# A change to a kernel

A Trainium2 kernel in raw Bass. Each change is traced through the code before it is run; then its result is given, and at the end why.

## The inputs

From the reference program:

~~~python
D_MODEL = 1024
BATCH = 1
SEQ = 1024
DEPTH = 1
HEAD_DIM = 64
MIX_WIDTH = D_MODEL
A_WIDTH = D_MODEL // 4
A_HEADS = A_WIDTH // HEAD_DIM
A_DK = HEAD_DIM
A_DV = HEAD_DIM
B_WIDTH = D_MODEL // 2
B_BLOCKS = B_WIDTH // HEAD_DIM
B_CONV = 4
LRU_C = 8.0
C_WIDTH = MIX_WIDTH - A_WIDTH - B_WIDTH
C_HEADS = C_WIDTH // HEAD_DIM
C_DV = HEAD_DIM
C_DK = C_DV // 2
C_GATE_RANK = 16
C_GATE_NORM = 16.0
CHUNK = 64
D_FF = 2688
FFN_CONV = 3
EPS = 1e-6
F_FLOOR = 1e-20
IN_SIZES = (A_HEADS * A_DK, A_HEADS * A_DK, A_HEADS * A_DV, A_HEADS * A_DV,
            B_WIDTH, B_WIDTH,
            C_HEADS * C_DK, C_HEADS * C_DK, C_WIDTH, C_WIDTH, C_GATE_RANK)
IN_SPLITS = tuple(int(s) for s in np.cumsum(IN_SIZES)[:-1])
IN_COLS = int(sum(IN_SIZES))
DEPTH_2 = 2
D_MIX = D_MODEL
DIFF_HEADS = D_MIX // 256
DIFF_QK_DIM = HEAD_DIM
DIFF_V_DIM = 2 * HEAD_DIM
DSA_HEADS = D_MIX // 256
DSA_DIM = HEAD_DIM
IDX_HEADS = D_MIX // 128
IDX_DIM = HEAD_DIM
FOX_HEADS = D_MIX // 256
def setup_inputs(seed=0):
    out = dict(first_inputs(seed))
    for name, value in second_inputs(seed + 1).items():
        if name != "x":
            out[name + "_2"] = value
    return out
def setup_inputs(seed=0):
    import zlib
    import numpy as np
    out = dict(_drawn_inputs(seed))
    spreads = {}
    factors = {'hgrn_norm': 3.836,
     'rg_b_a': 6.26,
     'rg_b_x': 4.231,
     'gla_b_gate': 4.09,
     'gla_norm': 3.833,
     'b_f_2': 64.0,
     'lam_q1_2': 4.803,
     'lam_k1_2': 7.592,
     'lam_q2_2': 3.426,
     'lam_k2_2': 3.443,
     'g_subln_2': 22.646}
    for name, (base, spread) in spreads.items():
        noise = np.random.default_rng([zlib.crc32(name.encode()), seed]).standard_normal(out[name].shape)
        drawn = base * np.exp(spread * noise) if base else spread * noise
        out[name] = jnp.asarray(drawn.astype(out[name].dtype))
    for name, factor in factors.items():
        out[name] = (out[name] * factor).astype(out[name].dtype)
    return out
~~~

## The kernel

This version passes the check below. Parts that the changes do not touch are left out, as marked.

~~~python
import math
from contextlib import ExitStack
import numpy as np
import concourse.bass as bass
from concourse import mybir
FP32 = mybir.dt.float32
BF16 = mybir.dt.bfloat16
INT32 = mybir.dt.int32
ACT = mybir.ActivationFunctionType
ALU = mybir.AluOpType
AX = mybir.AxisListType
P = 128
S = 1024
D = 1024
NT = S // P
KT = D // P
HALF = 512
EPS = 1e-6
LN_EPS = 1e-5
SUBLN_EPS = 1e-5
F_FLOOR = 1e-20
LRU_C = 8.0
NEG = -1e30
# ... lines 24 to 26 left out
ALPHA = (2 * DEPTH_2) ** 0.25
IDX_SCALE = 512 ** -0.5
TOPK = 256
BISECTIONS = 32
QK_SCALE = 64 ** -0.5
LEVELS = [64, 32, 16, 8, 4, 2, 1]
CONST_AT = {}
def _const_columns():
    at = 0
    for name, width in (("ident", P), ("swap", P), ("causal", P), ("pick", 4 * P),
                        ("level", 7 * 64), ("keep", S), ("cos", S), ("sin", S)):
# ... lines 38 to 46 left out
        at, width = CONST_AT[name]
# ... lines 48 to 57 left out
        block = i // b
        level[:, n, :] = (j[:, None] // (2 * b) == block[None, :]) & (j[:, None] % (2 * b) < b)
    put("level", level.reshape(P, -1))
    keep = np.ones(S)
# ... lines 62 to 67 left out
    inv = (np.float32(10000.0) ** (-np.arange(0, 64, 2, dtype=np.float32) / np.float32(64))).astype(np.float32)
    angle = (np.arange(S, dtype=np.float32)[:, None] * inv[None, :]).astype(np.float32)
    cos, sin = np.cos(angle).T, np.sin(angle).T
# ... lines 71 to 74 left out
    def __init__(self, nc, ctx):
        self.nc, self.ctx = nc, ctx
        self.psum = ctx.enter_context(nc.psum_tensor("psum", [P, 8, HALF], FP32))
        self.sems, self.sem_ctx = [], ctx.enter_context(ExitStack())
    def sem(self, name):
        s = self.sem_ctx.enter_context(self.nc.semaphore(name))
        self.sems.append(s)
        return s
# ... lines 83 to 85 left out
            def _(sp):
                for sem in self.sems:
                    sp.sem_clear(sem)
        self.sem_ctx.close()
        self.sems = []
    def pair(self, n):
        return self.psum[:, 2 * n:2 * n + 2, :].rearrange("p b n -> p (b n)")
class Own:
    def __init__(self, eng, sem):
        self.eng, self.sem, self.n = eng, sem, 0
    def __call__(self, instruction):
        instruction.then_inc(self.sem, 1)
        self.n += 1
        return self.n
    def wait(self, n=None):
        self.eng.wait_ge(self.sem, self.n if n is None else n)
    def then(self, instruction):
        self(instruction)
        self.wait()
def sbuf(nc, stack, name, shape, dtype=FP32):
    return stack.enter_context(nc.sbuf_tensor(name, shape, dtype))[(slice(None),) * len(shape)]
def bcast(row_ap):
    return row_ap.partition_broadcast(P)
def norm_stage(kit, tag, X, XT, ident, gain, bias=None, eps=EPS, keep=False):
    nc = kit.nc
    layer = bias is not None
    gain_in, squares, stats, root, rows, turned, copied, dve_own = (
        kit.sem(f"{tag}_{n}") for n in ("gain_in", "squares", "stats", "root", "rows", "turned", "copied",
                                        "dve_own"))
    with ExitStack() as mem:
        G = sbuf(nc, mem, f"{tag}_G", [P, D])
        B = sbuf(nc, mem, f"{tag}_B", [P, D]) if layer else None
        H = None if keep else sbuf(nc, mem, f"{tag}_H", [P, 2, D])
        junk = sbuf(nc, mem, f"{tag}_junk", [P, D])
        sums = sbuf(nc, mem, f"{tag}_sums", [P, NT])
        bn = sbuf(nc, mem, f"{tag}_bn", [P, NT, 2, 6])
        mv = sbuf(nc, mem, f"{tag}_mv", [P, NT, 2])
        eps_col = sbuf(nc, mem, f"{tag}_eps", [P, 1])
        dev = sbuf(nc, mem, f"{tag}_dev", [P, NT])
        inv = sbuf(nc, mem, f"{tag}_inv", [P, NT])
        with nc.Block() as block:
            @block.sync
            def _(sp):
                sp.dma_start(G[:, :], bcast(gain)).then_inc(gain_in, 16)
                if layer:
                    sp.dma_start(B[:, :], bcast(bias)).then_inc(gain_in, 16)
# ... lines 132 to 148 left out
            def _(dve):
# ... lines 150 to 160 left out
                for t in range(NT):
                    out = X[:, t, :] if keep else H[:, t % 2, :]
                    if not keep and t >= 2:
                        dve.wait_ge(turned, t - 1)
                    if layer:
# ... lines 166 to 168 left out
                        dve.tensor_tensor(out, out, B[:, :], ALU.add).then_inc(rows, 1)
                    else:
                        dve.scalar_tensor_tensor(out, X[:, t, :], inv[:, t:t + 1], G[:, :],
                                                 ALU.mult, ALU.mult).then_inc(rows, 1)
            @block.tensor
            def _(pe):
                for t in range(NT):
                    src = X[:, t, :] if keep else H[:, t % 2, :]
                    pe.wait_ge(rows, t + 1)
                    if t >= 2:
                        pe.wait_ge(copied, t - 1)
                    for k in range(KT):
                        last = pe.transpose(kit.pair(t % 2)[:, k * P:(k + 1) * P],
# ... lines 182 to 190 stand in the diff
    products, taken_act, taken_dve, act_own, dve_own, scaled, swapped = (
        kit.sem(f"{tag}_{n}") for n in ("products", "taken_act", "taken_dve", "act_own", "dve_own",
                                        "scaled", "swapped"))
    last_use = {}
# ... lines 195 to 200 stand in the diff
    with ExitStack() as mem:
        W = sbuf(nc, mem, f"{tag}_W", [P, slots, 1024]) if place is None else place
        if rope:
            cos, sin, swap = rope
            rot = sbuf(nc, mem, f"{tag}_rot", [P, 2, S]) if rot_place is None else rot_place
            straight = sbuf(nc, mem, f"{tag}_straight", [P, 2, S])
        with nc.Block() as block:
            def wait_taken(eng, u):
                if units[u].by == "act":
                    eng.wait_ge(taken_act, by_act.index(u) + 1)
                elif units[u].by == "rope":
                    eng.wait_ge(scaled, ropes.index(u) + 1)
                else:
                    eng.wait_ge(taken_dve, [v for v in by_dve if units[v].by == "dve"].index(u) + 1)
            @block.sync
            def _(sp):
                for i, (src, width) in enumerate(items):
                    if i >= slots:
                        sp.wait_ge(products, last_use[i - slots] + 1)
                    dst = W[:, i % slots, 0:width]
                    if len(src.shape) == 3:
                        dst = dst.rearrange("p (a n) -> p a n", a=src.shape[1])
                    sp.dma_start(dst, src).then_inc(w_in[i % slots], 16)
            @block.tensor
            def _(pe):
# ... lines 226 to 233 left out
                for u, unit in enumerate(units):
# ... lines 235 to 247 left out
                    else:
                        pack = KT // len(unit.items)
                        for c in range(0, unit.width, HALF):
                            e = min(unit.width, c + HALF)
                            for k in range(KT):
                                at = (k % pack) * unit.width
                                last = pe.matmul(out[:, c:e], XT[:, k, unit.t * P:(unit.t + 1) * P],
                                                 W[:, unit.items[k // pack] % slots, at + c:at + e],
                                                 start=k == 0, stop=k == KT - 1)
                    last.then_inc(products, 1)
                    if u - 1 in ropes:
                        swap_halves(ropes.index(u - 1))
                if len(units) - 1 in ropes:
                    swap_halves(len(ropes) - 1)
            @block.scalar
            def _(act):
# ... lines 264 to 274 stand in the diff
                        dve.tensor_tensor(dst, dst, kit.pair(3), ALU.add).then_inc(taken_dve, 1)
                        return
                    for i, tile in enumerate(split):
                        half = slice(64 * i, 64 * i + 64)
                        last = dve.tensor_tensor(tile[half, :], dst[half, :], kit.pair(3)[half, :], ALU.add)
                    last.then_inc(taken_dve, 1)
                for u in by_dve:
                    dve.wait_ge(products, u + 1)
# ... lines 283 to 305 left out
def copy_into(dst, rows=P, scale=1.0):
    width = dst.free_size()
    return lambda act, psum, own: act.activation(dst, psum[0:rows, 0:width], ACT.Copy, scale=scale)
def copy_into_dve(dst):
    width = dst.free_size()
    return lambda dve, psum, own: dve.tensor_copy(dst, psum[:, 0:width])
def rglru_stage(kit, BX, BG, XT, spare, d):
    nc = kit.nc
    NB = 4
    params, blocks, zeroed, ready, conv, gates, sig, decay, root, gelu, own_d, own_a, done = (
        kit.sem(f"lru_{n}") for n in ("params", "blocks", "zeroed", "ready", "conv", "gates", "sig", "decay",
                                      "root", "gelu", "own_d", "own_a", "done"))
    with ExitStack() as mem:
        XC, R = XT[:, 0:NB, :], XT[:, NB:2 * NB, :]
        GI = sbuf(nc, mem, "lru_GI", [P, NB, S])
        TH = sbuf(nc, mem, "lru_TH", [P, NB, S])
        A = BX[:, :, 3:3 + S]
        W = spare.rearrange("p (n j m) -> p n j m", n=2, j=NB)
# ... lines 324 to 339 left out
            def _(pool):
                pool.memset(W[:, :, :, :], 0.0).then_inc(zeroed, 1)
# ... lines 342 to 428 left out
def gate_prep_stage(kit, AF, AK, CLR, LF, spare, d):
    nc = kit.nc
    params, low, made, sg, lns, own_d, own_a, gate = (
        kit.sem(f"gp_{n}") for n in ("params", "low", "made", "sg", "lns", "own_d", "own_a", "gate"))
    with ExitStack() as mem:
        par = sbuf(nc, mem, "gp_par", [P, 3])
        lb = sbuf(nc, mem, "gp_lb", [P, 4])
        UP = sbuf(nc, mem, "gp_UP", [16, P])
# ... lines 437 to 439 left out
            def _(sp):
                with nc.allow_non_contiguous_dma(reason="a few hundred per-channel parameters"):
                    sp.dma_start(par[:, 0:2], d["hgrn_lower_bounds"].rearrange("(j p) -> p j", p=P)
                                 ).then_inc(params, 16)
                    sp.dma_start(par[:, 2:3], d["gla_b_gate"].rearrange("(j p) -> p j", p=P)
                                 ).then_inc(params, 16)
                sp.dma_start(UP[:, :], d["gla_w_gate_up"]).then_inc(params, 16)
            @block.tensor
            def _(pe):
                pe.wait_ge(params, 48)
                for c in range(2):
                    last = pe.matmul(kit.pair(0)[:, c * HALF:(c + 1) * HALF], UP[:, :],
                                     CLR[:, c * HALF:(c + 1) * HALF], start=True, stop=True)
                last.then_inc(low, 1)
# ... lines 454 to 492 left out
def gla_stage(kit, Q, K, LF, VA, VC, O, XT, spare, ident, level, keep):
    nc = kit.nc
    NL = len(LEVELS)
    VOUT = 256
    cums, refs, weights, mixed, state_w, kt_done, kt_taken, scored, placed, out_done, out_taken, \
        upd_done, upd_taken, own_d, own_a, sc0, masks = (
            kit.sem(f"gla_{n}") for n in ("cums", "refs", "weights", "mixed", "state_w", "kt_done", "kt_taken",
                                          "scored", "placed", "out_done", "out_taken", "upd_done", "upd_taken",
                                          "own_d", "own_a", "sc0", "masks"))
    tiles = [(0, 64, 0), (1, 64, 0), (2, 32, 0)]
    units = []
    for g, dk, _ in tiles:
# ... lines 505 to 508 left out
        C = XT[:, NL, :]
# ... lines 510 to 691 left out
def head_norm_stage(kit, tag, O, parts, heads, width, gains, eps, copies, ident, scale=None, silu=True):
    nc = kit.nc
    gain_in, sq, root, gated, sums, rows, turned, copied, own_d = (
        kit.sem(f"{tag}_{n}") for n in ("gain_in", "sq", "root", "gated", "sums", "rows", "turned", "copied",
                                        "own_d"))
    W = heads * width
    with ExitStack() as mem:
        G = sbuf(nc, mem, f"{tag}_G", [P, W])
        SQ = sbuf(nc, mem, f"{tag}_SQ", [P, 2, W])
        ss = sbuf(nc, mem, f"{tag}_ss", [P, NT, heads])
# ... lines 702 to 704 left out
            def _(sp):
                at = 0
                for g, n in gains:
                    sp.dma_start(G[:, at:at + n], bcast(g)).then_inc(gain_in, 16)
                    at += n
# ... lines 710 to 751 left out
            def _(pe):
                for t in range(NT):
                    pe.wait_ge(rows, t + 1)
                    if t >= 2:
                        pe.wait_ge(copied, t - 1)
                    for n, (c, _) in enumerate(copies):
                        last = pe.transpose(kit.pair(t % 2)[:, n * P:(n + 1) * P],
                                            O[:, t, c * P:(c + 1) * P], ident)
                    last.then_inc(turned, 1)
# ... lines 761 to 764 left out
    w_in = [kit.sem(f"{tag}_w_in{s}") for s in range(2)]
    products, added = kit.sem(f"{tag}_products"), kit.sem(f"{tag}_added")
    with ExitStack() as mem:
        W = sbuf(nc, mem, f"{tag}_W", [P, 2, K, chunk])
        with nc.Block() as block:
            @block.sync
            def _(sp):
                for c in range(n_chunks):
                    if c >= 2:
                        sp.wait_ge(products, NT * (c - 1))
                    sp.dma_start(W[:, c % 2, :, :], w_view[:, :, c * chunk:(c + 1) * chunk]
                                 ).then_inc(w_in[c % 2], 16)
# ... lines 777 to 789 left out
            def _(dve):
                for n in range(n_chunks * NT):
                    c, t = divmod(n, NT)
                    dve.wait_ge(products, n + 1)
                    x = X[:, t, c * chunk:(c + 1) * chunk]
                    dve.scalar_tensor_tensor(x, x, alpha, kit.psum[:, n % 8, 0:chunk], ALU.mult, ALU.add
                                             ).then_inc(added, 1)
# ... lines 797 to 799 left out
    w_in = [kit.sem(f"ffn_w_in{s}") for s in range(2 * SLOTS)]
    params, padded, products, gate_out, conv, gelu, prod, own_d = (
        kit.sem(f"ffn_{n}") for n in ("params", "padded", "products", "gate_out", "conv", "gelu", "prod", "own_d"))
    with ExitStack() as mem:
        W = sbuf(nc, mem, "ffn_W", [P, SLOTS, 2, KT * P])
        par = sbuf(nc, mem, "ffn_par", [P, 4, FT])
        G = sbuf(nc, mem, "ffn_G", [P, SLOTS, 2 + S])
# ... lines 807 to 902 left out
def first_block(kit, X, XT, C, d):
    nc = kit.nc
    ident = C("ident")
    tables = ExitStack()
    FIRST = sbuf(nc, tables, "FIRST", [P, ROPE_AT - FIRST_AT])
    level, keep = FIRST[:, 0:7 * 64], FIRST[:, 7 * 64:]
# ... lines 909 to 911 left out
        def _(sp):
            sp.dma_start(FIRST, d["constants"][:, FIRST_AT:ROPE_AT]).then_inc(first_in, 16)
            sp.wait_ge(first_in, 16)
    norm_stage(kit, "mixnorm", X, XT, ident, d["norm_mix"])
    mix = ExitStack()
    with mix:
# ... lines 918 to 921 left out
        Q = sbuf(nc, gla, "Q", [P, 3, S])
        K = sbuf(nc, gla, "K", [P, 3, S])
# ... lines 924 to 926 left out
        BX = sbuf(nc, lru, "BX", [P, 4, 3 + S])
        dst = ([Q[:, 0, :], Q[:, 1, :], AF[:, 0, :], AF[:, 1, :]] + [BX[:, j, 3:3 + S] for j in range(4)]
               + [BG[:, j, :] for j in range(4)] + [Q[:, 2, :], K[:, 2, :]])
        items = [(d["w_in_feat"][m], S) for m in range(14)] + [(d["w_in_lr"], KT * 16)]
        items += [(d["w_in_tok"][k * P:(k + 1) * P, :], 1024) for k in range(KT)]
        units = []
# ... lines 933 to 949 left out
            def _(pool):
                pool.memset(BX[:, :, 0:3], 0.0).then_inc(pad, 1)
        rglru_stage(kit, BX, BG, XT, K[:, 0, :], d)
        lru.close()
        OM = sbuf(nc, gla, "OM", [P, NT, 512])
# ... lines 955 to 973 left out
def keys_at(t):
    return P * t * (t + 1) // 2
KEYS = keys_at(NT)
def index_stage(kit, IQ, IW, IS, AM, causal):
    nc = kit.nc
    scored, bent, added, done, own_d = (kit.sem(f"ix_{n}") for n in ("scored", "bent", "added", "done", "own_d"))
    H = 8
    with ExitStack() as mem:
        R = sbuf(nc, mem, "ix_R", [P, 2, S])
        with nc.Block() as block:
# ... lines 984 to 997 left out
            def _(act):
                for j in range(NT * H):
                    n = P * (j // H + 1)
                    act.wait_ge(scored, j + 1)
                    if j >= 2:
                        act.wait_ge(added, j - 1)
                    act.activation(R[:, j % 2, 0:n], kit.pair(j % 2)[:, 0:n], ACT.Relu).then_inc(bent, 1)
            @block.vector
            def _(dve):
                own = Own(dve, own_d)
                for t in range(NT):
# ... lines 1009 to 1011 left out
                    for h in range(H):
                        j = t * H + h
                        dve.wait_ge(bent, j + 1)
                        if h:
                            dve.wait_ge(added, j)
                            ins = dve.scalar_tensor_tensor(out if h == H - 1 else acc, R[:, j % 2, 0:n],
                                                           IW[:, t, h:h + 1], acc, ALU.mult, ALU.add)
                        else:
                            ins = dve.tensor_scalar(acc, R[:, j % 2, 0:n], IW[:, t, h:h + 1], None, ALU.mult)
                        ins.then_inc(added, 1)
                    dve.wait_ge(added, (t + 1) * H)
# ... lines 1023 to 1085 stand in the diff
        @block.gpsimd
        def _(pool):
            for t in tiles:
                pool.memset(t, 0.0).then_inc(done, 1)
def attend_stage(kit, tag, heads, q, k, v, dv, O, out_at, ident, identb, mask, masked_all, decay=None,
                 minus_lam=None, v_at=lambda h: 0):
    nc = kit.nc
    maps = 2 if minus_lam is not None else 1
    jobs = [(t, h) for t in range(NT) for h in range(heads)]
    J = len(jobs)
# ... lines 1096 to 1101 left out
    scored, greatest, exped, ready, turned, taken_a, taken_v, summed, out, own_d = (
        kit.sem(f"{tag}_{n}") for n in ("scored", "greatest", "exped", "ready", "turned", "taken_a", "taken_v",
                                        "summed", "out", "own_d"))
    def groups_of(j):
        return [g for g, (jj, _, _) in enumerate(groups) if jj == j]
    with ExitStack() as mem:
        PR = sbuf(nc, mem, f"{tag}_PR", [P, RING, maps, S])
# ... lines 1109 to 1115 stand in the diff
                def scores(j):
                    t, h = jobs[j]
                    n = P * (t + 1)
                    for m in range(maps):
                        i = j * maps + m
# ... lines 1121 to 1231 left out
def prepare_stage(kit, l, LAM, IW, VS, FF, identb, causalb, ident, causal, d):
    nc = kit.nc
    params, ff, exps, own_d, own_a = (kit.sem(f"pr_{n}") for n in ("params", "ff", "exps", "own_d", "own_a"))
    with ExitStack() as mem:
# ... lines 1236 to 1240 left out
        ones = sbuf(nc, mem, "pr_ones", [4, S])
        with nc.Block() as block:
            @block.sync
            def _(sp):
                for n, name in enumerate(("lam_q1_2", "lam_q2_2", "lam_k1_2", "lam_k2_2")):
                    sp.dma_start(LV[:, n, :], bcast(d[name][l])).then_inc(params, 16)
                sp.dma_start(init, bcast(d["lam_init"][l])).then_inc(params, 16)
                with nc.allow_non_contiguous_dma(reason="four gate biases"):
                    sp.dma_start(bf, d["b_f_2"][l].rearrange("(p o) -> p o", o=1)).then_inc(params, 16)
            @block.scalar
            def _(act):
                act.wait_ge(params, 96)
                act.activation(E, FF, ACT.Abs, bias=bf).then_inc(own_a, 1)
                act.wait_ge(own_a, 1)
                act.activation(E, E, ACT.Exp, scale=-1.0).then_inc(own_a, 1)
                act.wait_ge(own_a, 2)
                act.activation(E, E, ACT.Ln, bias=1.0).then_inc(exps, 1)
                act.wait_ge(ff, 1)
                act.activation(dots, dots, ACT.Exp).then_inc(exps, 1)
            @block.vector
            def _(dve):
# ... lines 1262 to 1268 left out
                dve.tensor_reduce(dots, LV[:, 0:2, :], AX.X, ALU.add).then_inc(ff, 1)
                dve.wait_ge(exps, 1)
                own.then(dve.tensor_scalar(FF, FF, bf, 0.0, ALU.add, ALU.min))
                own.then(dve.tensor_tensor(FF, FF, E, ALU.subtract))
                own(dve.tensor_tensor_scan(FF, ones, FF, 0.0, ALU.mult, ALU.subtract))
                dve.wait_ge(exps, 2)
                own.then(dve.tensor_tensor(LAM[:, 0:1], dots[:, 1:2], dots[:, 0:1], ALU.subtract))
# ... lines 1276 to 1285 stand in the diff
    w_feat, w_tok = d["w2_feat"][l], d["w2_tok"][l]
    attn = ExitStack()
    with attn:
        identb = sbuf(nc, attn, "identb", [P, P], BF16)
        causalb = sbuf(nc, attn, "causalb", [P, P], BF16)
        early = ExitStack()
        SQ = sbuf(nc, early, "SQ", [P, 4, S])
# ... lines 1293 to 1304 stand in the diff
        units = []
        def take_keys(pair):
            def take(act, psum, own):
# ... lines 1308 to 1324 stand in the diff
                      rot_place=MB[:, 0:4 * S].bitcast(FP32).rearrange("p (a n) -> p a n", a=2))
# ... lines 1326 to 1334 stand in the diff
        attend_stage(kit, "fg", 4, lambda h, m, t: FQ[:, h // 2, t * P:(t + 1) * P],
                     lambda h, m, c, e: FQ[:, 2 + h, c:e],
                     lambda h, b: VS[:, b, 72 + P * (h // 2):200 + P * (h // 2)], 64, OM, 768, ident, identb,
                     lambda t, c, e: causalb, False,
                     v_at=lambda h: 64 * (h % 2),
# ... lines 1340 to 1352 stand in the diff
                     lambda h, m, c, e: DQ[:, 4 + 2 * h + m, c:e],
# ... lines 1354 to 1377 stand in the diff
            def _(sp):
                sp.dma_start(ROPE, d["constants"][:, ROPE_AT:ROPE_AT + 2 * S]).then_inc(tables, 16)
# ... lines 1380 to 1386 stand in the diff
    with ctx:
        kit = Kit(nc, ctx)
        X = sbuf(nc, ctx, "X", [P, NT, D])
        XT = sbuf(nc, ctx, "XT", [P, KT, S])
        CONST = sbuf(nc, ctx, "CONST", [P, FIRST_AT])
        def C(name):
            at, width = CONST_AT[name]
            return CONST[:, at:at + width]
        loaded = kit.sem("loaded")
        with nc.Block() as block:
            @block.sync
            def _(sp):
                sp.dma_start(X[:, :, :], d["x"].rearrange("(t p) n -> p t n", p=P)).then_inc(loaded, 16)
                sp.dma_start(CONST[:, :], d["constants"][:, 0:FIRST_AT]).then_inc(loaded, 16)
                sp.wait_ge(loaded, 32)
        first_block(kit, X, XT, C, d)
        second_block(kit, X, XT, C, d)
        stored = kit.sem("stored")
        with nc.Block() as block:
            @block.sync
            def _(sp):
                sp.dma_start(out.rearrange("(t p) n -> p t n", p=P), X[:, :, :]).then_inc(stored, 16)
                sp.wait_ge(stored, 16)
def _feature_tiles(w):
    k, n = w.shape
    return np.ascontiguousarray(w.reshape(k // P, P, n // P, P).transpose(2, 1, 0, 3)).reshape(n // P, P, k)
# ... lines 1413 to 1415 left out
def layout(inputs):
# ... lines 1417 to 1423 left out
    at = np.cumsum([0, 256, 256, 256, 256, 512, 512, 128, 128, 256, 256, 16])
# ... lines 1425 to 1428 left out
    d["ffn_w_gate"] = _feature_tiles(a["ffn_w_gate"][0])
    d["ffn_w_val"] = _feature_tiles(a["ffn_w_val"][0])
    at = np.cumsum([0, 512, 512, 512, 256, 64, 64, 512, 64, 8, 256, 256, 256, 4, 1024])
    feats, toks, narrow = [], [], []
# ... lines 1433 to 1440 stand in the diff
        d[n + "_2"] = a[n + "_2"]
    init = [0.8 - 0.6 * math.exp(-0.3 * l) for l in range(DEPTH_2)]
    d["lam_init"] = np.array([[i, 1.0 - i] for i in init], np.float32)
    return {n: np.ascontiguousarray(v) for n, v in d.items()}
# ... lines 1445 to 1455 left out
~~~

## The check

Each version is built for the chip and then run in the instruction-level simulator with its race detector on. The run must end, and the outputs must be finite and agree with the reference within bounds. A version can fail by a data race, a semaphore race, a deadlock, NaN or inf, wrong values, a read of memory that it has not written, or a refusal by the build. The simulator fills memory that was never written with NaN and refuses most reads of bytes that still belong to an earlier tile.

## Change 1, to the kernel above

~~~diff
--- before.py
+++ after.py
@@ -182,9 +182,10 @@
                                             src[:, k * P:(k + 1) * P], ident)
                     last.then_inc(turned, 1)
 class Unit:
-    def __init__(self, kind, items, width, by, take, t=0):
+    def __init__(self, kind, items, width, by, take, t=0, store=None):
         self.kind, self.items, self.width, self.by, self.take, self.t = kind, items, width, by, take, t
-def product_stage(kit, tag, XT, items, units, slots=8, rope=None, place=None, rot_place=None):
+        self.store = store
+def product_stage(kit, tag, XT, items, units, slots=8, rope=None, place=None, rot_place=None, beside=None):
     nc = kit.nc
     n_pairs = 3 if rope else 4
     w_in = [kit.sem(f"{tag}_w_in{s}") for s in range(slots)]
@@ -195,6 +196,8 @@
     for u, unit in enumerate(units):
         for i in unit.items:
             last_use[i] = u
+    stores = [u for u, unit in enumerate(units) if unit.store]
+    stored = [kit.sem(f"{tag}_stored{s}") for s in range(2)] if stores else []
     by_act = [u for u, unit in enumerate(units) if unit.by == "act"]
     by_dve = [u for u, unit in enumerate(units) if unit.by != "act"]
     ropes = [u for u, unit in enumerate(units) if unit.by == "rope"]
@@ -264,11 +267,23 @@
                 own = Own(act, act_own)
                 for u in by_act:
                     act.wait_ge(products, u + 1)
+                    if u in stores and stores.index(u) >= 2:
+                        n = stores.index(u)
+                        act.wait_ge(stored[n % 2], 16 * (n // 2))
                     units[u].take(act, kit.pair(u % n_pairs), own).then_inc(taken_act, 1)
+            @block.gpsimd
+            def _(pool):
+                for n, u in enumerate(stores):
+                    pool.wait_ge(taken_act, by_act.index(u) + 1)
+                    pool.dma_start(*units[u].store).then_inc(stored[n % 2], 16)
+                for s, sem in enumerate(stored):
+                    pool.wait_ge(sem, 16 * len(stores[s::2]))
             @block.vector
             def _(dve):
                 own = Own(dve, dve_own)
                 pending = []
+                if beside:
+                    beside(dve)
                 def add_partner(n, dst, split):
                     dve.wait_ge(swapped, n + 1)
                     if split is None:
@@ -1023,63 +1038,58 @@
                     own.then(dve.tensor_reduce(AM[:, t:t + 1], out, AX.X, ALU.max, apply_absolute_value=True))
                     dve.tensor_tensor(out[:, t * P:n], out[:, t * P:n], causal, ALU.add).then_inc(done, 1)
                 dve.wait_ge(done, NT)
-def topk_stage(kit, IS, AM, MB, causal):
+def topk_program(kit, mem, IS, AM, MB, A, B, R, causal):
     nc = kit.nc
     T0 = TOPK // P
     N = NT - T0
     own_d = kit.sem("tk_own_d")
-    with ExitStack() as mem:
-        lo, hi, mid, cnt, left = (sbuf(nc, mem, f"tk_{n}", [P, N]) for n in ("lo", "hi", "mid", "cnt", "left"))
-        ge = sbuf(nc, mem, "tk_ge", [P, 2, N], INT32)
-        A = sbuf(nc, mem, "tk_A", [P, S], BF16)
-        B = sbuf(nc, mem, "tk_B", [P, S], BF16)
-        R = sbuf(nc, mem, "tk_R", [P, S])
-        ones = sbuf(nc, mem, "tk_ones", [P, S], BF16)
-        with nc.Block() as block:
-            @block.vector
-            def _(dve):
-                own = Own(dve, own_d)
-                own(dve.memset(ones, 1.0))
-                own(dve.memset(MB[:, 0:keys_at(T0)], 0.0))
-                own.wait()
-                for t in range(T0):
-                    own(dve.tensor_copy(MB[:, keys_at(t) + t * P:keys_at(t) + (t + 1) * P], causal))
-                own(dve.tensor_scalar(lo, AM[:, T0:NT], -1.0, None, ALU.mult))
-                own(dve.tensor_scalar(hi, AM[:, T0:NT], 1.0 + 2.0 ** -20, 1e-37, ALU.mult, ALU.add))
-                own.wait()
-                for i in range(BISECTIONS):
-                    own.then(dve.tensor_tensor(mid, lo, hi, ALU.add))
-                    own.then(dve.tensor_scalar(mid, mid, 0.5, None, ALU.mult))
-                    for t in range(T0, NT):
-                        n = P * (t + 1)
-                        own(dve.tensor_scalar(A[:, 0:n] if t % 2 else B[:, 0:n], IS[:, keys_at(t):keys_at(t) + n],
-                                              mid[:, t - T0:t - T0 + 1], 0.0, ALU.is_ge, ALU.add,
-                                              accum_out=cnt[:, t - T0:t - T0 + 1]))
-                        if t % 2:
-                            own.wait()
+    lo, hi, mid, cnt, left = (sbuf(nc, mem, f"tk_{n}", [P, N]) for n in ("lo", "hi", "mid", "cnt", "left"))
+    ge = sbuf(nc, mem, "tk_ge", [P, 2, N], INT32)
+    one = sbuf(nc, mem, "tk_one", [P, 1], BF16)
+    def program(dve):
+        own = Own(dve, own_d)
+        own(dve.memset(one, 1.0))
+        own(dve.memset(MB[:, 0:keys_at(T0)], 0.0))
+        own.wait()
+        for t in range(T0):
+            own(dve.tensor_copy(MB[:, keys_at(t) + t * P:keys_at(t) + (t + 1) * P], causal))
+        own(dve.tensor_scalar(lo, AM[:, T0:NT], -1.0, None, ALU.mult))
+        own(dve.tensor_scalar(hi, AM[:, T0:NT], 1.0 + 2.0 ** -20, 1e-37, ALU.mult, ALU.add))
+        own.wait()
+        for i in range(BISECTIONS):
+            own.then(dve.tensor_tensor(mid, lo, hi, ALU.add))
+            own.then(dve.tensor_scalar(mid, mid, 0.5, None, ALU.mult))
+            for t in range(T0, NT):
+                n = P * (t + 1)
+                own(dve.tensor_scalar(A[:, 0:n] if t % 2 else B[:, 0:n], IS[:, keys_at(t):keys_at(t) + n],
+                                      mid[:, t - T0:t - T0 + 1], 0.0, ALU.is_ge, ALU.add,
+                                      accum_out=cnt[:, t - T0:t - T0 + 1]))
+                if t % 2:
                     own.wait()
-                    own(dve.tensor_scalar(ge[:, 0, :], cnt, float(TOPK), None, ALU.is_ge))
-                    own(dve.tensor_scalar(ge[:, 1, :], cnt, float(TOPK), None, ALU.is_lt))
-                    own.wait()
-                    own(dve.copy_predicated(lo, ge[:, 0, :], mid))
-                    own(dve.copy_predicated(hi, ge[:, 1, :], mid))
-                    own.wait()
-                for t in range(T0, NT):
-                    n = P * (t + 1)
-                    m = t - T0
-                    s = IS[:, keys_at(t):keys_at(t) + n]
-                    own(dve.tensor_scalar(A[:, 0:n], s, hi[:, m:m + 1], 0.0, ALU.is_ge, ALU.add,
-                                          accum_out=cnt[:, m:m + 1]))
-                    own(dve.tensor_scalar(B[:, 0:n], s, lo[:, m:m + 1], None, ALU.is_ge))
-                    own.wait()
-                    own(dve.tensor_scalar(left[:, m:m + 1], cnt[:, m:m + 1], -1.0, float(TOPK), ALU.mult, ALU.add))
-                    own.then(dve.tensor_tensor(B[:, 0:n], B[:, 0:n], A[:, 0:n], ALU.subtract))
-                    own.then(dve.tensor_tensor_scan(R[:, 0:n], ones[:, 0:n], B[:, 0:n], 0.0, ALU.mult, ALU.add))
-                    own.then(dve.scalar_tensor_tensor(B[:, 0:n], R[:, 0:n], left[:, m:m + 1], B[:, 0:n],
-                                                      ALU.is_le, ALU.mult))
-                    own.then(dve.tensor_tensor(A[:, 0:n], A[:, 0:n], B[:, 0:n], ALU.add))
-                    own.then(dve.tensor_scalar(MB[:, keys_at(t):keys_at(t) + n], A[:, 0:n], 1.0, -NEG,
-                                               ALU.subtract, ALU.mult))
+            own.wait()
+            own(dve.tensor_scalar(ge[:, 0, :], cnt, float(TOPK), None, ALU.is_ge))
+            own(dve.tensor_scalar(ge[:, 1, :], cnt, float(TOPK), None, ALU.is_lt))
+            own.wait()
+            own(dve.copy_predicated(lo, ge[:, 0, :], mid))
+            own(dve.copy_predicated(hi, ge[:, 1, :], mid))
+            own.wait()
+        for t in range(T0, NT):
+            n = P * (t + 1)
+            m = t - T0
+            s = IS[:, keys_at(t):keys_at(t) + n]
+            own(dve.tensor_scalar(A[:, 0:n], s, hi[:, m:m + 1], 0.0, ALU.is_ge, ALU.add,
+                                  accum_out=cnt[:, m:m + 1]))
+            own(dve.tensor_scalar(B[:, 0:n], s, lo[:, m:m + 1], None, ALU.is_ge))
+            own.wait()
+            own(dve.tensor_scalar(left[:, m:m + 1], cnt[:, m:m + 1], -1.0, float(TOPK), ALU.mult, ALU.add))
+            own.then(dve.tensor_tensor(B[:, 0:n], B[:, 0:n], A[:, 0:n], ALU.subtract))
+            own.then(dve.tensor_tensor_scan(R[:, 0:n], one.to_broadcast([P, n]), B[:, 0:n], 0.0, ALU.mult, ALU.add))
+            own.then(dve.scalar_tensor_tensor(B[:, 0:n], R[:, 0:n], left[:, m:m + 1], B[:, 0:n],
+                                              ALU.is_le, ALU.mult))
+            own.then(dve.tensor_tensor(A[:, 0:n], A[:, 0:n], B[:, 0:n], ALU.add))
+            own.then(dve.tensor_scalar(MB[:, keys_at(t):keys_at(t) + n], A[:, 0:n], 1.0, -NEG,
+                                       ALU.subtract, ALU.mult))
+    return program
 def clear_stage(kit, tag, tiles):
     done = kit.sem(f"{tag}_done")
     with kit.nc.Block() as block:
@@ -1109,7 +1119,7 @@
         PT = sbuf(nc, mem, f"{tag}_PT", [P, 2, NT, P])
         nmax = sbuf(nc, mem, f"{tag}_nmax", [P, J, maps])
         sums = sbuf(nc, mem, f"{tag}_sums", [P, J, maps])
-        inv = sbuf(nc, mem, f"{tag}_inv", [P, J, 3])
+        inv = sbuf(nc, mem, f"{tag}_inv", [P, J, 2 * maps - 1])
         with nc.Block() as block:
             @block.tensor
             def _(pe):
@@ -1276,10 +1286,143 @@
                 own(dve.tensor_tensor(LAM[:, 0:1], LAM[:, 0:1], init[:, 0:1], ALU.subtract))
                 own(dve.tensor_copy(LAM[:, 1:2], init[:, 1:2]))
                 own.wait()
+def finish_stage(kit, tag, O, GATE, w_out, X, XT, g_subln, keep_scale, ln_g, ln_b, ident):
+    nc = kit.nc
+    H = 4
+    gate_in = [kit.sem(f"{tag}_gate_in{s}") for s in range(2)]
+    (w_in, gains, sq, summed, root, inverse, scaled, turned, mixed, products, stats, ln_root, rows, ln_turned,
+     copied, own_d) = (kit.sem(f"{tag}_{n}") for n in (
+         "w_in", "gains", "sq", "summed", "root", "inverse", "scaled", "turned", "mixed", "products", "stats",
+         "ln_root", "rows", "ln_turned", "copied", "own_d"))
+    w_in = [w_in, kit.sem(f"{tag}_w_in_second")]
+    with ExitStack() as mem:
+        W = sbuf(nc, mem, f"{tag}_W", [P, KT, D])
+        GT = sbuf(nc, mem, f"{tag}_GT", [P, 2, KT, P])
+        SQ = sbuf(nc, mem, f"{tag}_SQ", [P, 2, H * P])
+        ss = sbuf(nc, mem, f"{tag}_ss", [P, NT, H])
+        G = sbuf(nc, mem, f"{tag}_G", [P, D])
+        B = sbuf(nc, mem, f"{tag}_B", [P, D])
+        gain = sbuf(nc, mem, f"{tag}_gain", [P, 1])
+        eps = sbuf(nc, mem, f"{tag}_eps", [P, 2])
+        bn = sbuf(nc, mem, f"{tag}_bn", [P, 2, 6])
+        mv = sbuf(nc, mem, f"{tag}_mv", [P, NT, 2])
+        dev = sbuf(nc, mem, f"{tag}_dev", [P, NT])
+        inv = sbuf(nc, mem, f"{tag}_inv", [P, NT])
+        with nc.Block() as block:
+            @block.sync
+            def _(sp):
+                def gates(t):
+                    sp.dma_start(GT[:, t % 2], GATE[:, :, t * P:(t + 1) * P]).then_inc(gate_in[t % 2], 16)
+                with nc.allow_non_contiguous_dma(reason="one gain per partition"):
+                    sp.dma_start(gain, g_subln.rearrange("(p o) -> p o", o=1)).then_inc(gains, 16)
+                gates(0)
+                for c in range(2):
+                    sp.dma_start(W[:, :, c * HALF:(c + 1) * HALF], w_out[:, :, c * HALF:(c + 1) * HALF]
+                                 ).then_inc(w_in[c], 16)
+                sp.dma_start(G, bcast(ln_g)).then_inc(gains, 16)
+                sp.dma_start(B, bcast(ln_b)).then_inc(gains, 16)
+                gates(1)
+                for t in range(2, NT):
+                    sp.wait_ge(mixed, t - 1)
+                    gates(t)
+            @block.scalar
+            def _(act):
+                for t in range(NT):
+                    if t >= 2:
+                        act.wait_ge(summed, t - 1)
+                    act.activation(SQ[:, t % 2, :], O[:, t, 0:H * P], ACT.Square).then_inc(sq, 1)
+                act.wait_ge(summed, NT + 1)
+                act.activation(ss, ss, ACT.Sqrt, scale=1.0 / P, bias=eps[:, 0:1]).then_inc(root, 1)
+                act.wait_ge(inverse, 1)
+                for t in range(NT):
+                    for h in range(H):
+                        o = O[:, t, h * P:(h + 1) * P]
+                        ins = act.activation(o, o, ACT.Copy, scale=ss[:, t, h:h + 1])
+                    ins.then_inc(scaled, 1)
+                for t in range(NT):
+                    act.wait_ge(stats, t + 1)
+                    act.activation(dev[:, t:t + 1], mv[:, t, 1:2], ACT.Sqrt, bias=eps[:, 1:2]).then_inc(ln_root, 1)
+                    act.wait_ge(ln_turned, t + 1)
+                    act.activation(XT[:, :, t * P:(t + 1) * P],
+                                   kit.pair(1).rearrange("p (k n) -> p k n", k=KT), ACT.Copy).then_inc(copied, 1)
+            @block.vector
+            def _(dve):
+                own = Own(dve, own_d)
+                own(dve.memset(eps[:, 0:1], SUBLN_EPS))
+                own.then(dve.memset(eps[:, 1:2], LN_EPS))
+                for t in range(NT):
+                    dve.wait_ge(sq, t + 1)
+                    dve.tensor_reduce(ss[:, t, :], SQ[:, t % 2, :].rearrange("p (h w) -> p h w", h=H),
+                                      AX.X, ALU.add).then_inc(summed, 1)
+                dve.sem_inc(summed, 1)
+                dve.wait_ge(gains, 48)
+                own.then(dve.tensor_scalar(gain, gain, keep_scale, None, ALU.mult))
+                dve.wait_ge(root, 1)
+                dve.reciprocal(ss, ss).then_inc(inverse, 1)
+                def gate(t):
+                    dve.wait_ge(gate_in[t % 2], 16 * (t // 2 + 1))
+                    dve.wait_ge(turned, t + 1)
+                    psum = kit.pair(0).rearrange("p (k n) -> p k n", k=KT)
+                    at = slice(t * P, (t + 1) * P)
+                    dve.scalar_tensor_tensor(XT[:, 0:H, at], psum[:, 0:H, :], gain, GT[:, t % 2, 0:H, :],
+                                             ALU.mult, ALU.mult)
+                    dve.tensor_tensor(XT[:, H:, at], psum[:, H:, :], GT[:, t % 2, H:, :], ALU.mult
+                                      ).then_inc(mixed, 1)
+                gate(0)
+                for t in range(NT):
+                    if t + 1 < NT:
+                        gate(t + 1)
+                    x = X[:, t, :]
+                    dve.wait_ge(products, t + 1)
+                    own.then(dve.scalar_tensor_tensor(x, x, ALPHA, kit.pair(2 + t % 2), ALU.mult, ALU.add))
+                    for n in range(2):
+                        own(dve.bn_stats(bn[:, n, :], x[:, n * HALF:(n + 1) * HALF]))
+                    own.wait()
+                    dve.bn_aggr(mv[:, t, :], bn).then_inc(stats, 1)
+                    dve.wait_ge(ln_root, t + 1)
+                    own.then(dve.reciprocal(inv[:, t:t + 1], dev[:, t:t + 1]))
+                    own.then(dve.tensor_scalar(x, x, mv[:, t, 0:1], inv[:, t:t + 1], ALU.subtract, ALU.mult))
+                    own.then(dve.tensor_tensor(x, x, G, ALU.mult))
+                    dve.tensor_tensor(x, x, B, ALU.add).then_inc(rows, 1)
+            @block.tensor
+            def _(pe):
+                def turn(t):
+                    pe.wait_ge(scaled, t + 1)
+                    if t:
+                        pe.wait_ge(mixed, t)
+                    for k in range(KT):
+                        last = pe.transpose(kit.pair(0)[:, k * P:(k + 1) * P], O[:, t, k * P:(k + 1) * P], ident)
+                    last.then_inc(turned, 1)
+                def turn_norm(t):
+                    pe.wait_ge(rows, t + 1)
+                    if t:
+                        pe.wait_ge(copied, t)
+                    for k in range(KT):
+                        last = pe.transpose(kit.pair(1)[:, k * P:(k + 1) * P], X[:, t, k * P:(k + 1) * P], ident)
+                    last.then_inc(ln_turned, 1)
+                turn(0)
+                for t in range(NT):
+                    if t + 1 < NT:
+                        turn(t + 1)
+                    else:
+                        pe.wait_ge(mixed, NT)
+                    if t >= 2:
+                        pe.wait_ge(rows, t - 1)
+                    for c in range(2):
+                        if t == 0:
+                            pe.wait_ge(w_in[c], 16)
+                        for k in range(KT):
+                            last = pe.matmul(kit.pair(2 + t % 2)[:, c * HALF:(c + 1) * HALF],
+                                             XT[:, k, t * P:(t + 1) * P], W[:, k, c * HALF:(c + 1) * HALF],
+                                             start=k == 0, stop=k == KT - 1)
+                    last.then_inc(products, 1)
+                    if t:
+                        turn_norm(t - 1)
+                turn_norm(NT - 1)
 def packed(w, c, e):
     return [(w[2 * k * P:(2 * k + 2) * P, c:e].rearrange("(a p) n -> p a n", a=2), 2 * (e - c))
             for k in range(KT // 2)]
-def layer(kit, l, X, XT, C, cos, sin, LAM, OM, d):
+def layer(kit, l, X, XT, C, cos, sin, LAM, OM, GATE, d):
     nc = kit.nc
     ident, causal, swap = C("ident"), C("causal"), C("swap")
     pick = C("pick").rearrange("p (h n) -> p h n", h=4)
@@ -1293,12 +1436,12 @@
         FQ = sbuf(nc, early, "FQ", [P, 6, S])
         VS = sbuf(nc, early, "VS", [P, NT, 328])
         FF = sbuf(nc, early, "FF", [4, S])
-        IW = sbuf(nc, early, "IW", [P, NT, 8])
         AM = sbuf(nc, early, "AM", [P, NT])
         MB = sbuf(nc, early, "MB", [P, KEYS], BF16)
         index = ExitStack()
+        IW = sbuf(nc, index, "IW", [P, NT, 8])
         IQ = sbuf(nc, index, "IQ", [P, 6, S])
-        items = [(w_feat[m], S) for m in range(12)] + [(d["w2_ff"][l], KT * 4)]
+        items = [(w_feat[m], S) for m in range(8)] + [(d["w2_ff"][l], KT * 4)]
         items += packed(w_tok, 0, 328)
         dst = [SQ[:, 0, :], SQ[:, 1, :], None] + [IQ[:, j, :] for j in range(4)] + [None]
         split = {2: (SQ[:, 2, :], SQ[:, 3, :]), 7: (IQ[:, 4, :], IQ[:, 5, :])}
@@ -1308,17 +1451,11 @@
                 act.activation(FQ[0:64, 2 + 2 * pair, :], psum[0:64, :], ACT.Copy)
                 return act.activation(FQ[64:P, 3 + 2 * pair, :], psum[64:P, :], ACT.Copy)
             return take
-        for m in range(12):
-            if m < 8:
-                units.append(Unit("feature", [m], P, "rope", (dst[m], QK_SCALE if m < 2 else 1.0,
-                                                              split.get(m))))
-            elif m < 10:
-                units.append(Unit("feature", [m], P, "act", copy_into(FQ[:, m - 8, :], scale=QK_SCALE)))
-            else:
-                units.append(Unit("feature", [m], P, "act", take_keys(m - 10)))
-        units.append(Unit("feature", [12], 4, "act", copy_into(FF, rows=4)))
+        for m in range(8):
+            units.append(Unit("feature", [m], P, "rope", (dst[m], QK_SCALE if m < 2 else 1.0, split.get(m))))
+        units.append(Unit("feature", [8], 4, "act", copy_into(FF, rows=4)))
         for t in range(NT):
-            units.append(Unit("token", list(range(13, 17)), 328, "act", copy_into(VS[:, t, :]), t))
+            units.append(Unit("token", list(range(9, 13)), 328, "act", copy_into(VS[:, t, :]), t))
         clear_stage(kit, "za", [t[64 * (1 - i % 2):64 * (2 - i % 2), :] for i, t in enumerate(
             [SQ[:, 2, :], SQ[:, 3, :], IQ[:, 4, :], IQ[:, 5, :]] + [FQ[:, 2 + j, :] for j in range(4)])])
         product_stage(kit, "pa", XT, items, units, rope=(cos, sin, swap), place=OM,
@@ -1326,9 +1463,24 @@
         prepare_stage(kit, l, LAM, IW, VS, FF, identb, causalb, ident, causal, d)
         IS = OM.rearrange("p t n -> p (t n)")[:, 0:KEYS]
         index_stage(kit, IQ, IW, IS, AM, causal)
-        topk_stage(kit, IS, AM, MB, causal)
         index.close()
         late = ExitStack()
+        DV = late.enter_context(nc.sbuf_tensor("DV", [P, NT, 512], FP32, side="right"))[:, :, :]
+        with ExitStack() as mem:
+            room = OM.rearrange("p t n -> p (t n)")[:, KEYS:]
+            staged = [room[:, n * S:(n + 1) * S] for n in range(2)]
+            flags = sbuf(nc, mem, "flags", [P, S], BF16)
+            topk = topk_program(kit, mem, IS, AM, MB, flags, room[:, 3 * S:3 * S + S // 2].bitcast(BF16),
+                                room[:, 2 * S:3 * S], causal)
+            items = [(w_feat[8 + m], S) for m in range(12)] + packed(w_tok, 328, 840)
+            units = [Unit("feature", [m], P, "act", copy_into(FQ[:, m, :], scale=QK_SCALE)) for m in range(2)]
+            units += [Unit("feature", [2 + m], P, "act", take_keys(m)) for m in range(2)]
+            units += [Unit("feature", [4 + m], P, "act",
+                           lambda act, psum, own, m=m: act.activation(staged[m % 2], psum, ACT.Silu),
+                           store=(GATE[:, m, :], staged[m % 2])) for m in range(KT)]
+            units += [Unit("token", list(range(12, 16)), 512, "act", copy_into(DV[:, t, :]), t)
+                      for t in range(NT)]
+            product_stage(kit, "tk", XT, items, units, slots=4, beside=topk)
         attend_stage(kit, "sp", 4, lambda h, m, t: SQ[:, h // 2, t * P:(t + 1) * P],
                      lambda h, m, c, e: SQ[:, 2 + h % 2, c:e], lambda h, b: VS[:, b, 0:P], 64, OM, 512,
                      ident, identb, lambda t, c, e: MB[:, keys_at(t) + c:keys_at(t) + e], True)
@@ -1340,13 +1492,10 @@
                      decay=lambda h, c, e: (pick[0:4, h, :], FF[:, c:e]))
         early.close()
         DQ = sbuf(nc, late, "DQ", [P, 12, S])
-        DV = sbuf(nc, late, "DV", [P, NT, 512])
-        items = [(w_feat[12 + m], S) for m in range(8)]
-        items += packed(w_tok, 328, 840)
+        items = [(w_feat[20 + m], S) for m in range(8)]
         units = [Unit("feature", [m], P, "rope", (DQ[:, m, :], QK_SCALE, None)) for m in range(4)]
         units += [Unit("feature", [m], P, "rope", (None, 1.0, (DQ[:, 2 * m - 4, :], DQ[:, 2 * m - 3, :])))
                   for m in range(4, 8)]
-        units += [Unit("token", list(range(8, 12)), 512, "act", copy_into(DV[:, t, :]), t) for t in range(NT)]
         clear_stage(kit, "zd", [DQ[64 * (1 - m % 2):64 * (2 - m % 2), 4 + m, :] for m in range(8)])
         product_stage(kit, "pd", XT, items, units, slots=4, rope=(cos, sin, swap))
         attend_stage(kit, "df", 4, lambda h, m, t: DQ[:, h, t * P:(t + 1) * P],
@@ -1354,24 +1503,15 @@
                      lambda h, b: DV[:, b, 128 * h:128 * h + 128], 128, OM, 0, ident, identb,
                      lambda t, c, e: causalb, False, minus_lam=LAM[:, 0:1])
         late.close()
-    with ExitStack() as gates:
-        GT = sbuf(nc, gates, "GT", [P, NT, D])
-        items = [(w_tok[k * P:(k + 1) * P, 840:1864], 1024) for k in range(KT)]
-        units = [Unit("token", list(range(KT)), 1024, "act",
-                      lambda act, psum, own, t=t: act.activation(GT[:, t, :], psum, ACT.Silu), t)
-                 for t in range(NT)]
-        product_stage(kit, "pg", XT, items, units)
-        head_norm_stage(kit, "sn", OM, [(0, D, GT)], 4, 128, [(d["g_subln_2"][l], 128)] * 4, SUBLN_EPS,
-                        [(k, XT[:, k, :]) for k in range(KT)], ident, scale=LAM[:, 1:2], silu=False)
-    residual_stage(kit, "wo2", [XT[:, k, :] for k in range(KT)],
-                   d["w_out_2"][l].rearrange("(k p) n -> p k n", p=P), X, ALPHA, 512)
-    norm_stage(kit, "ln2", X, XT, ident, d["ln_g_2"][l], bias=d["ln_b_2"][l], eps=LN_EPS, keep=True)
+    finish_stage(kit, "fin", OM, GATE, d["w_out_2"][l].rearrange("(k p) n -> p k n", p=P), X, XT,
+                 d["g_subln_2"][l], LAM[:, 1:2], d["ln_g_2"][l], d["ln_b_2"][l], ident)
 def second_block(kit, X, XT, C, d):
     nc = kit.nc
     with ExitStack() as mem:
         ROPE = sbuf(nc, mem, "ROPE", [P, 2 * S])
         LAM = sbuf(nc, mem, "LAM", [P, 2])
         OM = sbuf(nc, mem, "OM2", [P, NT, D])
+        GATE = nc.dram_tensor("GATE", (P, KT, S), FP32).ap()
         tables = kit.sem("tables")
         with nc.Block() as block:
             @block.sync
@@ -1380,7 +1520,7 @@
                 sp.wait_ge(tables, 16)
         kit.clear_semaphores()
         with nc.Fori(0, DEPTH_2) as l:
-            layer(kit, l, X, XT, C, ROPE[:, 0:S], ROPE[:, S:2 * S], LAM, OM, d)
+            layer(kit, l, X, XT, C, ROPE[:, 0:S], ROPE[:, S:2 * S], LAM, OM, GATE, d)
             kit.clear_semaphores()
 def build(nc, d, out):
     ctx = ExitStack()
@@ -1433,8 +1573,9 @@
     for l in range(DEPTH_2):
         dq, dk, dv, sq, sk, sv, iq, ik, iw, fq, fk, fv, ff, gate = [
             a["w_in_2"][l][:, at[n]:at[n + 1]] for n in range(14)]
-        feats.append(_feature_tiles(np.concatenate([sq, sk, sk, iq, ik, ik, fq, fk, dq, dk], 1)))
-        toks.append(np.concatenate([sv, iw, fv, dv, gate], 1))
+        feats.append(_feature_tiles(np.concatenate([sq, sk, sk, iq, ik, ik, fq, fk,
+                                                      gate, dq, dk], 1)))
+        toks.append(np.concatenate([sv, iw, fv, dv], 1))
         narrow.append(_narrow_tile(ff))
     d["w2_feat"], d["w2_tok"], d["w2_ff"] = np.stack(feats), np.stack(toks), np.stack(narrow)
     for n in ("b_f", "lam_q1", "lam_k1", "lam_q2", "lam_k2", "g_subln", "w_out", "ln_g", "ln_b"):
~~~

### Trace

1. Hunks in order.
- `Unit.store`; `product_stage(beside=)`.
- Semaphores `stored[0..1]`.
- ScalarE waits on `stored`; GpSimd stores to DRAM; VectorE runs `beside`.
- `topk_program`: `A`, `B`, `R` are passed in; `ones` becomes `one.to_broadcast`.
- Attention `inv` becomes `[P, J, 2*maps-1]`.
- `finish_stage`: PSUM pairs 0–3, 19 semaphores, tiles W, GT, SQ, ss, G, B.
- `layer`: `IW` moves to `index`; "pa" drops four features, token items become 9–12.
- Stage "tk": `DV` on the right side, `staged`, `R`, `B` in the tail of `OM`, stores to `GATE`.
- "pd" uses `w_feat[20+m]` with no token units; "pg", "sn", "wo2", "ln2" are replaced.
- DRAM `GATE`; `layout` moves `gate` into the features.

2. Weight indices. Tiles: sq 0–1, sk|sk 2, iq 3–6, ik|ik 7, fq 8–9, fk 10–11, gate 12–19, dq 20–23, dk 24–27. "tk" takes 8–19 and "pd" takes 20–27. Token columns are 64+8+256=328, then dv 328–840. In "tk", items 12–15 fill slots 0–3, each loaded after `products` reaches `last_use`+1 of items 8–11; `pack`=2, so `at + e` ends at 1024. TensorE's `w_in` waits are left out.

3. Does the tail of `OM` fit? `KEYS`=128·36=4608, so `room` has 3584 words: `staged` 0–2048, `R` 2048–3072, `B` 3072–3584 (1024 bf16). All are disjoint from `IS`, and each is written before it is read.

4. Stores. Gate units are u=4..11, n=0..7. GpSimd waits `taken_act` ≥ u+1 before reading `staged[n%2]`. ScalarE at n=2 waits `stored[0]` ≥16, at n=3 `stored[1]` ≥16, at n=7 `stored[1]` ≥48. Can two DMAs share a count? The Trainium skill, "DMA: Bandwidth & Descriptors", warns that two in-flight DMAs on one semaphore can. Store n needs unit n, which waited for store n−2, so each semaphore has one DMA in flight. The final waits are 64 each, so `GATE` is complete before the stage ends. Stages without stores get an empty GpSimd body.

5. Top-k beside the products. VectorE touches IS, AM, MB, `flags`, `R`, `B`; ScalarE writes FQ, `staged`, DV; nothing overlaps, and only ScalarE reads PSUM. The `own` waits are unchanged, and `one` is set before the first `own.wait()`. The zero halves of FQ still come from "za". The live halves are written in "tk", ahead of "fg". On a zero-step operand in a scan the Trainium skill does not say; its value 1.0 equals the old `ones`.

6. Space in bytes per partition. Lasting: X, XT, OM 98304; CONST 7·512=3584; ROPE 8192; LAM 8; identb and causalb 512; sum 110600. `early`: SQ 16384, FQ 24576, VS 10496, FF 4096, AM 32, MB 9216 = 64800; running total 175400. The limit is about 208 KiB, about 212,800.
- "tk": DV 16384, flags 2048, W 16384, small tiles 170 → 210386.
- "sp" and "fg": DV 16384, PT 8192, three tiles of 128 → 200360, plus PR = RING·4096. RING is left out. In "df" the passing code holds 110600+49152+16384+8192+896=185224 plus RING·8192, which bounds RING at 3. Total 212648, which is about 200 below the limit before padding.
- finish: about 160 KiB.
The indexing of the smaller `inv` is left out. Semaphores: 36 removed, 13+19=32 added.

7. `summed`. ScalarE waits t−1 for t=2..7 (values 1..6), then 9. `dve.sem_inc(summed, 1)` is a sequencer instruction, and the Trainium skill, "PSUM — Partial Sum Buffer", says such an increment can fire before earlier engine work completes. Can it meet a wait early? It follows `dve.wait_ge(sq, 8)`, and `sq`=8 comes from the Square that ScalarE issues after its wait for 6. The only wait left is 9, which needs all eight reduces plus this increment. No wait sits at 7 or 8. The `eps` memsets complete at `own.then` ahead of the reduces, so the Sqrt reads written bytes.

8. Norm chain: Sqrt → `root` → reciprocal → `inverse` → in-place Copy on O → `scaled` → `turn(t)`. The Squares read O before the Copy overwrites it, ordered through `sq` and `summed`. `gain` waits for `gains` ≥48, the total of three DMAs, and is scaled under `own.then`.

9. `gate(t)` waits `gate_in[t%2]` ≥16·(t//2+1): 16, 16, 32, … 64 at t=7. The reload `gates(t)` waits `mixed` ≥ t−1, which is gate t−2. Pair 0 is rewritten by `turn(t)` after `mixed` ≥ t. `mixed` rides on the second of two VectorE instructions; they write disjoint XT rows on a strict FIFO queue. Each has a single PSUM tensor input.

10. Matmul t reads XT tile t. `turn(t+1)` waited `mixed` ≥ t+1, and t=7 has `pe.wait_ge(mixed, NT)`. Pair 2+t%2 is reused after `rows` ≥ t−1, past the VectorE read of tile t−2. Pair 1 is reused after `copied` ≥ t. ScalarE overwrites XT tile t after `ln_turned` ≥ t+1, raised by transposes that follow matmul t, and matmuls complete in program order. `bn` is rewritten only after `ln_root`, which follows `bn_aggr` through `stats`. Each output is 512 columns, one bank, with `start` at k=0.

11. Is there a cycle? TensorE: turn0, turn1 (`mixed` 1), mm0, turn2 (`mixed` 2), mm1, turn_norm0 (`rows` 1). VectorE: gate0, gate1, `products` 1, `stats` 1, `ln_root` 1, `rows` 1, gate2. Trip 1 needs `ln_root` 2, after ScalarE's copy 0, which needs `ln_turned` 1; that depends on `rows` 1 and `mixed` 2. On the last trip mm7 needs `mixed` 8 (gate7, in VectorE's trip 6) and `rows` 6, then turn_norm6 and turn_norm7 need `rows` 7 and 8. Every wait is met.

12. Values. After the transpose, partition p of tile k<4 is channel p of head k, so `gain`=g_subln[p]·LAM[:,1] applies per partition. sqrt(ss/128+eps) is the RMS over 128 channels. Tiles 4–7 are gated only, and `GATE[:, m, :]` is silu of gate tile m. The residual α·x+product and the layer norm with G and B follow, refilling XT for l=1. XT stays intact until "pd" has finished.

13. Weighing. No printed line yields a race, a cycle or a wrong index. The possible faults, in order met: a refusal for space at "sp" (about 200 bytes of margin) or of a new operand form (`side="right"`, the broadcast, Copy with a pointer scale), then the extra increment on `summed`. The riskiest new access is the Sqrt on `ss`, closed by `act.wait_ge(summed, NT + 1)`, which needs all nine increments. The version is expected to pass.

Verdict before the run: it passes the check (chance of passing: 66 in 100).

### Result

The version failed with a semaphore race.

~~~text
SemaphoreRace: Pool (I-7900) drains, which waits for semaphore $250 tk_stored0 to reach 128, the software DGE's count for the DMAs it queued on it, but the semaphore is at 64 after being decremented or cleared without a dma_reset: on hardware Pool is still waiting (dma_reset the semaphore before clearing it).
~~~

## Trying a fix

The message puts `tk_stored0` at 64 where Pool's drain needs 128. Stage "tk" has eight stores; n=0, 2, 4, 6 use `stored[0]`, so one layer adds 4·16=64. `nc.Fori(0, DEPTH_2)` runs that twice, with `kit.clear_semaphores()` between. `sp.sem_clear` returns the semaphore to 0, but the software DGE keeps its own count: 64, then 128. On the second trip the semaphore ends at 64 and Pool still drains for 128. The new line `pool.dma_start(*units[u].store)` set this off. A repair can reset that count or queue the stores without the software DGE. Step 4 checked only counts within one stage. ScalarE already writes `staged` and waits on `stored`, so issuing there avoids a reset and leaves SP's load order alone. No other printed Pool DMA lies in the loop.

~~~diff
--- before.py
+++ after.py
@@ -272,11 +272,9 @@
                         act.wait_ge(stored[n % 2], 16 * (n // 2))
                     units[u].take(act, kit.pair(u % n_pairs), own).then_inc(taken_act, 1)
-            @block.gpsimd
-            def _(pool):
-                for n, u in enumerate(stores):
-                    pool.wait_ge(taken_act, by_act.index(u) + 1)
-                    pool.dma_start(*units[u].store).then_inc(stored[n % 2], 16)
+                    if u in stores:
+                        act.wait_ge(taken_act, by_act.index(u) + 1)
+                        act.dma_start(*units[u].store).then_inc(stored[stores.index(u) % 2], 16)
                 for s, sem in enumerate(stored):
-                    pool.wait_ge(sem, 16 * len(stores[s::2]))
+                    act.wait_ge(sem, 16 * len(stores[s::2]))
             @block.vector
             def _(dve):
~~~

ScalarE's DMAs use the hardware DGE, like SP's weight loads, whose semaphores are already cleared on each trip. The wait on `taken_act` completes the Silu before its store reads `staged`; the old waits of 16, 32 and 48 guard reuse, and both final waits of 64 complete `GATE`. No cycle arises, since the DMAs wait for nothing else. The message belongs to the second trip, so the first apparently ran through `finish_stage`. Values and second-trip hazards remain the risk. Chance of passing: 85 in 100.

The patched version passed the check.

The run confirms that the store path closes the race and that the version agrees with the reference over both trips; it was not run on a chip. The patch cures the fault: `stored` is no longer fed by the software DGE. It gives up issuing stores from GpSimd beside ScalarE, which now waits for its own Silu before each store. Keeping the Pool stores and adding a `dma_reset` before `sp.sem_clear(sem)` would be another place, untested.

## Why change 1 failed

The rule comes from the message: a semaphore on which the software DGE counts its DMAs needs a `dma_reset` before it is cleared, if a later Pool drain waits for that count. The Trainium skill, "DMA: Bandwidth & Descriptors", puts GpSimd DMAs on the software generator and those of SP and ACT on the hardware one. Before the change every printed DMA was issued from `sp`, and GpSimd's printed work was memsets, so the same clear met no such count. On hardware, by the message, Pool would still be waiting.

The trace in hindsight. Step 4 followed `stored` through one trip only and concluded "The final waits are 64 each, so `GATE` is complete before the stage ends." That count is right for one trip. No step visited `kit.clear_semaphores()` inside `nc.Fori(0, DEPTH_2)`; step 12 touched l=1 only for XT. The printed `sp.sem_clear(sem)`, the two-trip loop and the only printed `pool.dma_start` together marked the place, though the rule itself came with the message. Step 13's "No printed line yields a race, a cycle or a wrong index" is therefore false, and its list of possible faults leaves this one out.

The risks ranked in step 13 (space at "sp", `side="right"`, the broadcast, Copy with a pointer scale, `dve.sem_inc(summed, 1)`) all remain in the patched version, so the check objects to none; that settles nothing about the chip.

To carry over. When a change issues DMAs from the GpSimd queue on a semaphore that the kernel later clears, follow that semaphore past the clear, in a loop into the second trip. Check that a `dma_reset` precedes the clear, or that the DMAs are issued from SP or ACT instead.
